# A change to a kernel

A Trainium2 kernel in raw Bass for eight cores. Each change is traced through the code before it is run; then its result is given, and at the end why.

## The inputs

From the reference program:

~~~python
D_MODEL = 2048
BATCH = 8
SEQ = 2048
DEPTH = 2
BRANCH = D_MODEL
HEAD_DIM = 128
FOX_HEADS = BRANCH // HEAD_DIM
DIFF_HEADS = BRANCH // (2 * HEAD_DIM)
DIFF_VDIM = 2 * HEAD_DIM
N_MIXERS = 2
N_FOX = (DEPTH + 1) // 2
N_DIFF = DEPTH // 2
FOX_IN = 4 * BRANCH + FOX_HEADS
DIFF_IN = 4 * BRANCH
NUM_BUCKETS = 32
MAX_DISTANCE = 128
Q_BLOCK = 128
ALPHA = (2 * DEPTH) ** 0.25
BETA = (8 * DEPTH) ** -0.25
LN_EPS = 1e-5
RMS_EPS = 1e-5
kernel_name = 'hybrid_fox_diffattn_deepnorm'
def setup_inputs(seed: int = 0) -> dict:
    key = jax.random.key(seed)
    ks = jax.random.split(key, 13)
    f32 = jnp.float32
    x = jax.random.normal(ks[0], (BATCH, SEQ, D_MODEL), f32)
    fox_w_in = jax.random.normal(ks[1], (N_FOX, D_MODEL, FOX_IN), f32) * D_MODEL ** -0.5
    fox_b_f = jax.random.uniform(ks[2], (N_FOX, FOX_HEADS), f32, minval=1.0, maxval=6.0)
    fox_w_out = jax.random.normal(ks[3], (N_FOX, BRANCH, D_MODEL), f32) * (BRANCH ** -0.5) * BETA
    diff_w_in = jax.random.normal(ks[4], (N_DIFF, D_MODEL, DIFF_IN), f32) * D_MODEL ** -0.5
    diff_lam_q = jax.random.normal(ks[5], (N_DIFF, 2, HEAD_DIM), f32) * 0.1
    diff_lam_k = jax.random.normal(ks[6], (N_DIFF, 2, HEAD_DIM), f32) * 0.1
    diff_subln_g = 1.0 + 0.02 * jax.random.normal(ks[7], (N_DIFF, DIFF_VDIM), f32)
    diff_w_out = jax.random.normal(ks[8], (N_DIFF, BRANCH, D_MODEL), f32) * (BRANCH ** -0.5) * BETA
    rel_bias = jax.random.normal(ks[9], (NUM_BUCKETS, DIFF_HEADS), f32) * 0.5
    ln_g = 1.0 + 0.02 * jax.random.normal(ks[10], (DEPTH, D_MODEL), f32)
    ln_b = 0.02 * jax.random.normal(ks[11], (DEPTH, D_MODEL), f32)
    return {'x': x, 'fox_w_in': fox_w_in, 'fox_b_f': fox_b_f, 'fox_w_out': fox_w_out,
            'diff_w_in': diff_w_in, 'diff_lam_q': diff_lam_q, 'diff_lam_k': diff_lam_k,
            'diff_subln_g': diff_subln_g, 'diff_w_out': diff_w_out, 'rel_bias': rel_bias,
            'ln_g': ln_g, 'ln_b': ln_b}
~~~

## The kernel

This version passes the check below. Parts that the changes do not touch are left out, as marked.

~~~python
import math
from contextlib import ExitStack
import numpy as np
import concourse.bass as bass
import concourse.mybir as mybir
from concourse.bass_utils import run_bass_kernel_spmd
F32 = mybir.dt.float32
BF16 = mybir.dt.bfloat16
AF = mybir.ActivationFunctionType
ALU = mybir.AluOpType
AX = mybir.AxisListType
S = 2048
D = 2048
NB = 16
# ... lines 15 to 18 left out
RMS_EPS = 1e-5
SCALE = 128 ** -0.5
NUM_BUCKETS = 32
MAX_DISTANCE = 128
TOP = 3.0e38
# ... lines 24 to 29 stand in the diff
NGF = 2
HALF = 16416
SLICES = 4
Q, K, V, Z, Y = range(5)
def t5_bucket(n):
    max_exact = NUM_BUCKETS // 2
    if n < max_exact:
        return n
    v = np.log(np.float32(max(n, 1)) / np.float32(max_exact)) / np.float32(math.log(MAX_DISTANCE / max_exact))
# ... lines 39 to 51 stand in the diff
    return close + list(range(2 * I - 1))
# ... lines 53 to 58 stand in the diff
PIECES = []
def add_group(kind, of, index):
# ... lines 61 to 64 left out
        first = [(Q, i) for i in range(6)] + [(K, i) for i in range(6)] + [(Q, 6), (Q, 7), (K, 6), (K, 7)]
# ... lines 66 to 75 left out
FIRST += [add_group(Z, 0, i) for i in range(8)]
for U in range(16):
# ... lines 78 to 84 stand in the diff
            done = upto
    else:
# ... lines 87 to 89 left out
        steps = [[(g, q)] for g in groups for q in range(4)]
# ... lines 91 to 96 stand in the diff
    for t, pieces in enumerate(PIECES[U]):
# ... lines 98 to 101 left out
PROJECTED = []
n_out = {Q: 0, K: 0, Z: 0, Y: 0}
n_made = {False: 0, True: 0}
for kind, of, index in GROUPS:
    counts = K if kind == V else kind
    n_out[counts] += 1
    EVICTED.append((counts, n_out[counts]))
    n_made[kind == Y] += 1
    PROJECTED.append(n_made[kind == Y])
def tile_end(n):
    return max(PROJECTED[GROUP[n % 4, n // 4, i]] for i in range(8))
TURN_X, TURN_G = {}, {}
for b in range(NB):
    y = lambda block, p4: GROUP[Y, 0, 4 * block + p4]
# ... lines 116 to 123 stand in the diff
                if q == 1 and due and due[0][:2] <= (U, t) and g not in TURN_X:
# ... lines 125 to 135 stand in the diff
    while t >= len(PIECES[U]):
# ... lines 137 to 147 stand in the diff
        place(RESIDUAL, U - 2, 40, (0, h))
        place(RESIDUAL, U - 2, 40, (1, h))
# ... lines 150 to 154 left out
        for q, after in enumerate((5, 6, 9, 10)):
# ... lines 156 to 164 left out
def build_program():
    nc = bass.Bass("TRN2", target_bir_lowering=False)
# ... lines 167 to 173 stand in the diff
    w_out = [dram_in("w_out%d" % i, [4, 128, KC * 512]) for i in range(2)]
    w_f = dram_in("w_f", [128, KC * 16])
# ... lines 176 to 182 left out
    escr = nc.dram_tensor("escr", [8, 128, EW], F32).ap()
    x1d = nc.dram_tensor("x1d", [S, D], F32).ap()
    gd = nc.dram_tensor("gd", [NB, 128, D], BF16).ap()
    wo_bf = [nc.dram_tensor("wo_bf%d" % i, [4, 128, KC * 512], BF16).ap() for i in range(2)]
    with ExitStack() as st:
        sb = lambda n, s, d: st.enter_context(nc.sbuf_tensor(n, s, d))
        sem = lambda n: st.enter_context(nc.semaphore(n))
        H = [sb("H%d" % i, [128, HALF], BF16) for i in range(4)]
        W = sb("W", [128, 3, KC, 256], BF16)
# ... lines 192 to 209 stand in the diff
        def x_chunk(li, tc):
            return H[X_HOME[li][tc // 2]][:, tc % 2 * 8192:(tc % 2 + 1) * 8192].rearrange("p (k t) -> p k t", k=KC)
        def x_block(li, b):
            return x_chunk(li, b // 4)[:, :, b % 4 * 128:(b % 4 + 1) * 128]
        def unit_part(U, lo, hi):
            return H[UNIT_HOME[U // 8][U % 2]][:, lo:hi]
        def q_of(U):
            return unit_part(U, 0, 4096).rearrange("p (m t) -> p m t", m=2)
        def k_of(U):
            return unit_part(U, 4096, 8192).rearrange("p (m t) -> p m t", m=2)
# ... lines 220 to 226 stand in the diff
            return H[WO_HOME[li][p4 // 2]][:, p4 % 2 * 8192:(p4 % 2 + 1) * 8192].rearrange("p (k n) -> p k n", k=KC)
# ... lines 228 to 231 left out
        cneg = FD[:, 0:512].bitcast(F32).rearrange("p (b h) -> p b h", b=16)
# ... lines 233 to 243 stand in the diff
        spv = spf.rearrange("p (b h) -> p b h", b=16)
        tot = E[:, 800:1312].bitcast(F32).rearrange("p (b h) -> p b h", b=16)
# ... lines 246 to 249 left out
        prod = E[:, 2848:3360].bitcast(F32)
# ... lines 251 to 267 stand in the diff
        s_wv = sem("w_first_v")
        s_x = [None, None] + [[sem("x%d_part%d" % (c, q)) for q in range(2)] for c in range(2, 4)]
        s_w = [sem("w_slot%d" % i) for i in range(3)]
        s_wz = sem("w_first_z")
# ... lines 272 to 279 left out
        s_eb = [sem("bias_tile%d_in" % i) for i in range(2)]
        s_half, s_ones = sem("half_set"), sem("ones_set")
        s_proj, s_y = sem("group_projected"), sem("y_projected")
        s_out = {Q: sem("q_evicted"), K: sem("kv_evicted"), Z: sem("z_gated"), Y: sem("y_evicted")}
        s_tanh, s_zg = sem("tanh_made"), sem("gain_put_on")
        s_f, s_fadd, s_fexp, s_fln, s_fsum, s_fdve = (sem("forget_projected"), sem("forget_added"), sem("forget_exp"),
                                                      sem("forget_log"), sem("forget_summed"), sem("forget_steps"))
        s_lam, s_lamx, s_brow, s_bexp = sem("lambda_steps"), sem("lambda_exp"), sem("bias_rows"), sem("bias_rows_exp")
        s_fbias = sem("fox_bias_made")
# ... lines 289 to 296 stand in the diff
        s_sq, s_st, s_cen, s_row, s_cast = (sem("row_squares"), sem("row_stats"), sem("row_centred"), sem("row_done"), sem("row_cast"))
        def gst_wait(e, R):
            e.wait_ge(s_gst[R % NGF], 16 * (R // NGF + 1))
        def tensor(e):
# ... lines 301 to 342 left out
            def output(g, quarter):
# ... lines 344 to 353 left out
                if quarter == 3:
                    ins.then_inc(s_y, 1)
            def turn_gated(g, R):
# ... lines 357 to 363 stand in the diff
                                          ident[:])
                ins.then_inc(s_turn, 1)
# ... lines 366 to 408 left out
            def scores(U, t):
                I, m, j = TILES[t]
                G = U * NT + t
                i0 = 2 * I if j <= 2 * I else 2 * I + 1
# ... lines 413 to 419 stand in the diff
                if G >= 2:
# ... lines 421 to 430 stand in the diff
                    e.wait_ge(s_near, NEAR[U, t] + 1)
                else:
# ... lines 433 to 450 stand in the diff
            first_chunks()
            for g in FIRST[8:]:
                kind, _, idx = GROUPS[g]
# ... lines 454 to 461 left out
                if kind == Z and idx == 2:
# ... lines 463 to 474 stand in the diff
                if kind == Q:
                    e.wait_ge(s_proj, PROJECTED[g])
                    e.activation(out=q_of(U)[:, idx % 2, idx // 2 * 512:(idx // 2 + 1) * 512], in_=pb[bank_of(g)],
                                 func=AF.Copy).then_inc(s_out[Q], 1)
                elif kind == Z:
# ... lines 480 to 482 left out
                    if U == 8 and idx == 0:
                        e.wait_ge(s_xtp, 2 * NB)
                    e.activation(out=th[idx % 2], in_=pb[bank_of(g)], func=AF.Tanh, scale=0.5).then_inc(s_tanh, 1)
            def exponential(U, t):
# ... lines 487 to 512 stand in the diff
                if n >= 2:
                    e.wait_ge(s_sq, n - 1)
                e.activation(out=junk_row[li][:, n % 2, :], in_=xres[b % 2][:, p4 * 512:(p4 + 1) * 512], func=AF.Square,
                             accum_out=lnst[:, b % 2 * 16 + 4 + p4:b % 2 * 16 + 5 + p4]).then_inc(s_sq, 1)
# ... lines 517 to 527 left out
            for g in FIRST:
                if GROUPS[g][0] == Z and GROUPS[g][2] == 0:
# ... lines 530 to 534 left out
                    e.activation(out=misc[:, 2:4], in_=misc[:, 0:2], func=AF.Exp).then_inc(s_lamx, 1)
                evict(g)
                if GROUPS[g][0] == Z and GROUPS[g][2] == 2:
                    e.wait_ge(s_brow, 1)
# ... lines 539 to 553 stand in the diff
                        cast_row(b, h)
        def vector(e):
            def evict(g):
# ... lines 557 to 561 left out
                elif kind == V and U < 8:
                    e.wait_ge(s_proj, PROJECTED[g])
                    e.tensor_copy(out=v_fox(U)[:, 2 * idx:2 * idx + 2, :, 0:128],
# ... lines 565 to 571 stand in the diff
                                           scalar=1.0, in1=src, op0=ALU.add, op1=ALU.mult).then_inc(s_out[Z], 1)
# ... lines 573 to 617 left out
            def fox_bias(U):
# ... lines 619 to 621 left out
                for m in range(2):
                    h = 2 * U + m
                    e.tensor_tensor(out=bias2[U % 2][:, m, :, :], in0=cneg[:, :, h:h + 1].to_broadcast([128, 16, 8]),
# ... lines 625 to 651 stand in the diff
                e.wait_ge(s_acc, 2 * R + m + 1)
                if m == 0 and R >= NGT:
                    e.wait_ge(s_turn, R - NGT + 1)
                if m == 0:
                    e.wait_ge(s_out[Z], 8 * U + I + 1)
                e.reciprocal(out=rin[:, c:c + 2], in_=ps[:, 4 + 2 * m:6 + 2 * m, 128]).then_inc(s_rcp, 1)
                e.wait_ge(s_rcp, 2 * R + m + 1)
                for k in range(2):
                    ins = e.scalar_tensor_tensor(out=GT[:, R % NGT, k, m * 128:(m + 1) * 128], in0=pb[4 + 2 * m + k][:, 0:128],
# ... lines 661 to 697 stand in the diff
                    gst_wait(e, R - NGF)
# ... lines 699 to 726 left out
            for g in FIRST:
# ... lines 728 to 732 left out
                if kind == Z and idx == 1:
                    forget_prefix()
# ... lines 735 to 740 stand in the diff
                for t, pieces in enumerate(PIECES[U]):
                    if t == 60 and U < 7:
# ... lines 743 to 765 stand in the diff
                        row_affine(U // 8, b, q)
        def gpsimd(e):
# ... lines 768 to 778 left out
            def cast_w_out(li, q, part):
# ... lines 780 to 795 stand in the diff
                e.wait_ge(s_st, 4 * n + 4)
                e.tensor_single_scalar(out=lnst[:, so + 12:so + 13], in_=lnst[:, so + 12:so + 13], scalar=LN_EPS, op=ALU.add).then_inc(s_leps, 1)
# ... lines 798 to 813 left out
                                in_=x_t[tc, :, q * 4096:(q + 1) * 4096].rearrange("p (k t) -> p k t", t=512)).then_inc(s_x[tc][q], 16)
# ... lines 815 to 820 stand in the diff
            for n in range(4, 7):
                load_w(n)
            e.wait_ge(s_half, 1)
            for U in range(16):
                for t, pieces in enumerate(PIECES[U]):
                    for g, quarter in pieces:
                        kind, of, idx = GROUPS[g]
                        if quarter == 3 and kind != Y and idx == 7:
                            n = 4 * of + kind + 3
                            if n == 33:
                                continue
# ... lines 832 to 841 stand in the diff
            def store_gated(R):
                U, I = R // 8, R % 8
# ... lines 844 to 863 left out
            def store_row(li, b, h):
                e.wait_ge(s_row, 4 * (li * NB + b) + 2 * h + 2)
                dst = x1d if li == 0 else y_out
                e.dma_start(out=dst[b * 128:(b + 1) * 128, h * 1024:(h + 1) * 1024],
# ... lines 868 to 876 stand in the diff
                e.dma_start(out=wo_of(li, p4).rearrange("p k n -> p (k n)"), in_=wo_bf[li][p4]).then_inc(s_wo[p4], 16)
# ... lines 878 to 885 stand in the diff
            e.dma_start(out=ones_f, in_=consts[:, 256:384]).then_inc(s_small[3], 16)
            e.dma_start(out=lqb, in_=lam_q.partition_broadcast(128)).then_inc(s_small[4], 16)
            e.dma_start(out=lkb, in_=lam_k.partition_broadcast(128)).then_inc(s_small[5], 16)
# ... lines 889 to 895 stand in the diff
            e.dma_start(out=escr, in_=bass.AP(erow.tensor, 0, [[EW, 8], [0, 128], [1, EW]])).then_inc(s_es, 16)
            e.wait_ge(s_es, 16)
            load_bias(8)
            load_bias(9)
# ... lines 900 to 908 stand in the diff
                        load_bias(U + 1)
# ... lines 910 to 963 left out
    consts = make_consts()
# ... lines 965 to 967 left out
~~~

## The check

Each version is built for the chip and then run in the instruction-level simulator with its race detector on. The run must end, and the outputs must be finite and agree with the reference within bounds. A version can fail by a data race, a semaphore race, a deadlock, NaN or inf, wrong values, a read of memory that it has not written, or a refusal by the build. The simulator fills memory that was never written with NaN and refuses most reads of bytes that still belong to an earlier tile.

## Change 1, to the kernel above

~~~diff
--- before.py
+++ after.py
@@ -24,6 +24,8 @@
 EW = 383
 LAMBDA_INIT = 0.8 - 0.6 * math.exp(-0.3)
 NT = 144
+NC = 96
+NAT = 4
 LAG = 3
 NPT = 5
 NGT = 2
@@ -39,13 +41,14 @@
     large = max_exact + int(np.float32(v) * np.float32(NUM_BUCKETS - max_exact))
     return min(large, NUM_BUCKETS - 1)
 def make_consts():
-    c = np.zeros((128, 3 * 128 + EW), np.float32)
+    c = np.zeros((128, 4 * 128 + EW), np.float32)
     c[:, 0:128] = np.eye(128, dtype=np.float32)
     c[:, 128:256] = np.triu(np.ones((128, 128), np.float32))
     c[:, 256:384] = 1.0
-    for m in range(127, EW):
-        c[t5_bucket(m - 127), 384 + m] += 1.0
-        c[31, 384 + m] -= 1.0
+    c[:, 384:512] = np.tril(np.ones((128, 128), np.float32))
+    for m in range(256):
+        c[t5_bucket(255 - m), 512 + m] += 1.0
+        c[31, 512 + m] -= 1.0
     return c
 def key_order(I):
     close = [j for j in (2 * I, 2 * I + 1, 2 * I - 1) if j >= 0]
@@ -53,6 +56,18 @@
 TILES = [(I, m, j) for I in range(8) for m in range(2) for j in key_order(I)]
 def row_end(tile):
     return tile[2] == key_order(tile[0])[-1]
+CHUNKS = []
+for i in range(16):
+    near = max(i - 1, 0) * 128
+    for lo, hi in [(near, (i + 1) * 128)] + [(k, min(k + 512, near)) for k in range(0, near, 512)]:
+        CHUNKS += [(i, m, lo, hi - lo) for m in range(2)]
+FIRST_CHUNK = [min(t for t in range(NC) if CHUNKS[t][0] == i) for i in range(16)]
+LAST_CHUNK = [max(t for t in range(NC) if CHUNKS[t][0] == i) for i in range(16)]
+PARTS = [math.ceil((i + 1) / 4) for i in range(16)]
+def p_slot(n):
+    return (n // 16 * 15 + max(n % 16 - 1, 0)) % 2
+def p_last(n):
+    return n - 2 if n % 16 > 2 else n // 16 * 16 + (-2, -2, -1)[n % 16]
 ROW_STEP = [max(t for t in range(NT) if TILES[t][0] == I) + LAG for I in range(8)]
 Y_ORDER = [0, 1, 4, 2, 3, 5, 6, 7] + list(range(8, 64))
 GROUPS = []
@@ -78,7 +93,7 @@
     if U % 8 < 7:
         groups = projection(U + 1, (Q, K, V, Z) if U % 8 < 6 else (Q, K, V))
         pieces = [(g, q) for g in groups for q in range(4)]
-        total, steps, done = NT + LAG, [], 0
+        total, steps, done = NT + LAG if U < 8 else NC, [], 0
         for i in range(total):
             upto = math.ceil((i + 1) * len(pieces) / total)
             steps.append(pieces[done:upto])
@@ -91,6 +106,7 @@
         if U == 15:
             steps += [[] for _ in range(16)]
     PIECES.append(steps)
+GATE_STEP = [LAST_CHUNK[i] + PARTS[i] + 7 for i in range(16)]
 GROUP = {what: g for g, what in enumerate(GROUPS)}
 STEP_END = {}
 for U in range(16):
@@ -116,8 +132,8 @@
     for h, g in enumerate((y(b + 1, 3) if b < 15 else GROUP[Q, 8, 3], y(b + 2, 0) if b < 14 else GROUP[Q, 8, 0 if b == 14 else 4])):
         TURN_X[g] = (b, h)
 for li in range(2):
-    due = [(U, ROW_STEP[I] + (6 if li == 0 else 12), U * 8 + I) for U in range(8 * li, 8 * li + 8) for I in range(8)]
-    due = [(U, t, R) if U % 8 == 7 or t < NT + LAG else (U + 1, t - NT - LAG, R) for U, t, R in due]
+    due = [(U, ROW_STEP[I] + 6 if li == 0 else GATE_STEP[2 * I + 1] + 2, U * 8 + I) for U in range(8 * li, 8 * li + 8) for I in range(8)]
+    due = [(U, t, R) if U % 8 == 7 or t < len(PIECES[U]) else (U + 1, t - len(PIECES[U]), R) for U, t, R in due]
     for U in range(8 * li, 8 * li + 8):
         for t, pieces in enumerate(PIECES[U]):
             for g, q in pieces:
@@ -125,11 +141,16 @@
                     TURN_G[g] = due.pop(0)[2]
     assert not due
 NEAR = {}
-for U in range(16):
+for U in range(8):
     for t, (I, m, j) in enumerate(TILES):
-        if j >= 2 * I - (U >= 8):
+        if j >= 2 * I:
             NEAR[U, t] = len(NEAR)
-FIRST_NEAR = NEAR[8, 0]
+FIRST_NEAR = len(NEAR)
+EXPS = [NT * U if U < 8 else NT * 8 + NC * (U - 8) for U in range(17)]
+for U in range(8, 16):
+    for t, (i, m, lo, _) in enumerate(CHUNKS):
+        if t - FIRST_CHUNK[i] < 2:
+            NEAR[U, t] = len(NEAR)
 def at_step(table, U, t):
     return table[(U, t)] if (U, t) in table else []
 def place(table, U, t, what):
@@ -137,11 +158,24 @@
         t -= len(PIECES[U])
         U += 1
     table.setdefault((U, t), []).append(what)
-SQUARE_HEAD, GATE = {}, {}
+WEIGH, COMBINE, TURN_A, OUT_A, PRODUCT, SQUARE_HEAD, GATE = {}, {}, {}, {}, {}, {}, {}
+PART_END = {}
 SQUARE_ROW, STATS, AFFINE, CAST, STORE, RESIDUAL, LOAD_G = {}, {}, {}, {}, {}, {}, {}
-for R in range(64, 128):
-    place(SQUARE_HEAD, R // 8, ROW_STEP[R % 8] + 3, R)
-    place(GATE, R // 8, ROW_STEP[R % 8] + 7, R)
+parts = 0
+for n in range(128):
+    U, i = 8 + n // 16, n % 16
+    end = LAST_CHUNK[i]
+    place(WEIGH, U, end + 1, n)
+    for c in range(PARTS[i]):
+        what = (n, c, parts)
+        place(COMBINE, U, end + 1 + c, what)
+        place(TURN_A, U, end + 2 + c, what)
+        place(OUT_A, U, end + 3 + c, what)
+        place(PRODUCT, U, end + 4 + c, what)
+        parts += 1
+    PART_END[n] = parts
+    place(SQUARE_HEAD, U, end + 4 + PARTS[i], n)
+    place(GATE, U, GATE_STEP[i], n)
 for li in range(2):
     U = 8 * li + 7
     for h in range(2):
@@ -167,7 +201,7 @@
     dram_in = lambda n, s: nc.dram_tensor(n, s, F32, kind="ExternalInput").ap()
     x_in = dram_in("x", [S, D])
     x_t = dram_in("x_t", [4, 128, KC * 512])
-    consts = dram_in("consts", [128, 3 * 128 + EW])
+    consts = dram_in("consts", [128, 4 * 128 + EW])
     ln_g = dram_in("ln_g", [DEPTH, D])
     ln_b = dram_in("ln_b", [DEPTH, D])
     w_in = [dram_in("w_in%d" % i, [4, 8, 128, KC * 256]) for i in range(2)]
@@ -192,18 +226,20 @@
         E = sb("E", [128, 16384], BF16)
         T4 = sb("T4", [128, 2048], BF16)
         FD = sb("FD", [128, 2048], BF16)
-        OV = sb("OV", [128, 2048], BF16)
-        PT = sb("PT", [128, NPT, 256], BF16)
+        JR = sb("JR", [128, 1024], BF16)
+        PA = sb("PA", [128, 2560], BF16)
         GT = sb("GT", [128, NGT, 2, 256], BF16)
         GF = sb("GF", [128, NGF, 2, 256], BF16)
-        EB = sb("EB", [128, 2, 2, 128], F32)
+        EB = sb("EB", [128, 2, 256], F32)
         gain = sb("gain", [128, 256], F32)
-        junk_head = sb("junk_head", [128, 2, 256], BF16)
         misc = sb("misc", [128, 8], F32)
         rin = sb("rin", [128, 16], F32)
+        hst = sb("hst", [128, 4, 8], F32)
+        lsum = sb("lsum", [128, 2, 2, 5], F32)
         lnst = sb("lnst", [128, 32], F32)
         ident = sb("ident", [128, 128], BF16)
         tri_bf = sb("tri_bf", [128, 128], BF16)
+        tril_bf = sb("tril_bf", [128, 128], BF16)
         ps = st.enter_context(nc.psum_tensor("ps", [128, 8, 512], F32))
         pb = [ps[:, i, :] for i in range(8)]
         X_HOME, UNIT_HOME, WO_HOME = ((0, 1), (1, 3)), ((2, 3), (0, 2)), ((2, 0), (0, 1))
@@ -220,7 +256,7 @@
         def v_fox(U):
             return unit_part(U, 8192, 12320).rearrange("p (b m c) -> p b m c", b=16, m=2)
         def v_diff(U):
-            return unit_part(U, 8192, 12320).rearrange("p (b c) -> p b c", b=16)
+            return unit_part(U, 8192, 12288).rearrange("p (b c) -> p b c", b=16)
         def z_of(U):
             return unit_part(U, 12320, 16416).rearrange("p (b c) -> p b c", b=16)
         def wo_of(li, p4):
@@ -233,11 +269,17 @@
         crefn = FD[:, 512:1024].bitcast(F32).rearrange("p (b h) -> p b h", b=16)
         bias2 = [FD[:, 1024 + k * 512:1536 + k * 512].bitcast(F32).rearrange("p (m j i) -> p m j i", m=2, j=16) for k in range(2)]
         Pf = [FD[:, k * 512:(k + 1) * 512].bitcast(F32) for k in range(2)]
-        o0n = FD[:, 1024:2048].bitcast(F32).rearrange("p (i c) -> p i c", i=2)
-        ov = [OV[:, k * 1024:(k + 1) * 1024].bitcast(F32).rearrange("p (i c) -> p i c", i=2) for k in range(2)]
+        PT = PA[:, 0:NPT * 256].rearrange("p (k c) -> p k c", k=NPT)
+        AT = PA[:, 0:NAT * 512].rearrange("p (k c) -> p k c", k=NAT)
+        junk_head = PA[:, 2048:2560].rearrange("p (k c) -> p k c", k=2)
         lng = E[:, 0:4096].bitcast(F32)
         lnb = E[:, 4096:8192].bitcast(F32)
         xres = [E[:, 8192 + k * 4096:12288 + k * 4096].bitcast(F32) for k in range(2)]
+        LATE = (16 - 1 - 8) * 16 + 9
+        def p_of(n, m):
+            home = H[3][:, 1024:9216] if n >= LATE else E[:, 0:8192]
+            at = (p_slot(n) * 2 + m) * 2048 + (128 if n % 16 == 1 else 0)
+            return home[:, at:at + 128 * (n % 16 + 1)]
         wf = E[:, 0:256].rearrange("p (k h) -> p k h", k=16)
         bfb = E[:, 256:288].bitcast(F32)
         spf = E[:, 288:800].bitcast(F32)
@@ -251,17 +293,18 @@
         oh = E[:, 3360:4126].bitcast(F32)
         er = E[:, 4128:4894].bitcast(F32)
         tbt = E[:, 4896:4912].bitcast(F32)
-        junk_row = [(OV, H[3])[li][:, 0:1024].rearrange("p (k c) -> p k c", k=2) for li in range(2)]
+        junk_row = [(JR, H[3])[li][:, 0:1024].rearrange("p (k c) -> p k c", k=2) for li in range(2)]
         neglam = misc[:, 5:6]
         half = misc[:, 6:8]
         GSLOT = (0, 1)
         gb = [[W[:, GSLOT[li], 8 * k:8 * k + 8, :].rearrange("p a c -> p (a c)").rearrange("p (k t) -> p k t", k=KC)
                for k in range(2)] for li in range(2)]
         turn_g = {k: pb[k][:, 0:256].bitcast(BF16).rearrange("p (b f t) -> p b f t", b=2, f=2) for k in (2, 3)}
+        turn_a = {k: pb[k].bitcast(BF16)[:, 0:512] for k in (4, 5)}
         turn_x = {k: pb[k].bitcast(BF16).rearrange("p (k t) -> p k t", k=8) for k in (2, 3)}
         def bank_of(g):
             return (2 + g) % 8 if g < 8 else 2 + g % 2
-        s_ident, s_tri = sem("ident_in"), sem("tri_in")
+        s_ident, s_tri, s_tril = sem("ident_in"), sem("tri_in"), sem("tril_in")
         s_small = [sem("setup%d_in" % i) for i in range(8)]
         s_x0 = [sem("x0_slice%d" % i) for i in range(SLICES)]
         s_w0 = [sem("w0_slice%d" % i) for i in range(SLICES)]
@@ -289,8 +332,10 @@
         s_ebm = sem("bias_tile_masked")
         s_score, s_exp, s_near = sem("scores_made"), sem("exponentials_made"), sem("near_tile_multiplied")
         s_acc, s_free = sem("map_accumulated"), sem("accumulator_freed")
-        s_rcp, s_rlam, s_ssq, s_eps, s_rstd = (sem("reciprocals_made"), sem("lambda_put_on"), sem("squares_summed"), sem("eps_added"),
-                                               sem("rms_made"))
+        s_rcp = sem("reciprocals_made")
+        s_weigh, s_comb, s_ta, s_oa, s_prod = (sem("maps_weighed"), sem("maps_combined"), sem("difference_transposed"),
+                                               [sem("difference%d_turned_out" % k) for k in range(2)], sem("products_made"))
+        s_ssq, s_eps, s_rstd, s_rg = sem("squares_summed"), sem("eps_added"), sem("rms_made"), sem("rms_over_sum")
         s_gated, s_turn, s_gfm = sem("row_gated"), sem("gated_transposed"), sem("gated_turned_out")
         s_xtp, s_xt = sem("x1_transposed"), sem("x1_turned_out")
         s_leps, s_lnr = sem("row_eps_added"), sem("row_rms_made")
@@ -357,7 +402,7 @@
                 bank_wait(g + 1)
                 if R == 0:
                     e.wait_ge(s_ident, 16)
-                e.wait_ge(s_free if R < 64 else s_gated, 2 * R + 2 if R < 64 else R - 63)
+                e.wait_ge(s_free if R < 64 else s_gated, 2 * R + 2 if R < 64 else 2 * (R - 63))
                 for f in range(2):
                     for k in range(2):
                         ins = e.transpose(turn_g[bank_of(g + 1)][:, k, f, :], GT[:, R % NGT, k, f * 128:(f + 1) * 128],
@@ -413,7 +458,7 @@
                 w = (2 * I + 2 - i0) * 128
                 if t == 0:
                     e.wait_ge(s_out[Q], 8 * (U + 1))
-                    e.wait_ge(s_out[K], 16 * U + 8 if U % 8 else 16 * U + 16)
+                    e.wait_ge(s_out[K], 16 * U + 8 if U else 16)
                     if U == 0:
                         e.wait_ge(s_fdve, 18)
                         e.wait_ge(s_bexp, 1)
@@ -421,10 +466,42 @@
                     e.wait_ge(s_exp, G - 1)
                 e.matmul(pb[t % 2][:, 0:w], lhsT=k_of(U)[:, m, j * 128:(j + 1) * 128], rhs=q_of(U)[:, m, i0 * 128:i0 * 128 + w],
                          start=True, stop=True).then_inc(s_score, 1)
+            def score_chunk(U, t):
+                i, m, lo, w = CHUNKS[t]
+                G = EXPS[U] + t
+                if t == 0:
+                    e.wait_ge(s_out[Q], 8 * (U + 1))
+                    e.wait_ge(s_out[K], 16 * U + 8 if U > 8 else 16 * U + 16)
+                e.wait_ge(s_exp, G - 1)
+                e.matmul(pb[t % 2][:, 0:w], lhsT=q_of(U)[:, m, i * 128:(i + 1) * 128], rhs=k_of(U)[:, m, lo:lo + w],
+                         start=True, stop=True).then_inc(s_score, 1)
+            def turn_difference(n, c, a):
+                e.wait_ge(s_comb, a + 1)
+                if a < 2:
+                    e.wait_ge(s_free, 128)
+                else:
+                    e.wait_ge(s_oa[a % 2], a // 2)
+                for k in range(min(4, n % 16 + 1 - 4 * c)):
+                    ins = e.transpose(turn_a[4 + a % 2][:, k * 128:(k + 1) * 128], p_of(n, 0)[:, (4 * c + k) * 128:(4 * c + k + 1) * 128],
+                                      ident[:])
+                ins.then_inc(s_ta, 1)
+            def product(n, c, a):
+                U, i = 8 + n // 16, n % 16
+                e.wait_ge(s_oa[a % 2], a // 2 + 1)
+                if c == 0:
+                    if i == 0:
+                        e.wait_ge(s_out[K], 16 * (U + 1))
+                    if n < 2:
+                        e.wait_ge(s_free, 128)
+                    else:
+                        e.wait_ge(s_gated, n - 1)
+                for k in range(min(4, i + 1 - 4 * c)):
+                    ins = e.matmul(pb[6 + n % 2][:, 0:256], lhsT=AT[:, a % NAT, k * 128:(k + 1) * 128], rhs=v_diff(U)[:, 4 * c + k, :],
+                                   start=(c == 0 and k == 0), stop=(4 * c + k == i))
+                ins.then_inc(s_prod, 1)
             def values(U, t):
                 I, m, j = TILES[t]
                 G, A = U * NT + t, 2 * (U * 8 + I) + m
-                fox = U < 8
                 i0 = 2 * I if j <= 2 * I else 2 * I + 1
                 first, last = j == key_order(I)[0], row_end(TILES[t])
                 if (U, t) in NEAR:
@@ -433,18 +510,14 @@
                     e.wait_ge(s_exp, G + 1)
                 if t == 0:
                     e.wait_ge(s_out[K], 16 * (U + 1))
-                    if U % 8 < 2:
-                        e.wait_ge(s_ones, U // 8 * 2 + U % 8 + 1)
+                    if U < 2:
+                        e.wait_ge(s_ones, U + 1)
                 if first:
                     if A >= 2:
                         e.wait_ge(s_free, A - 1)
                 for k in range(i0 - 2 * I, 2):
-                    if fox:
-                        out, rhs = pb[4 + 2 * m + k][:, 0:129], v_fox(U)[:, j, m, :]
-                    else:
-                        out, rhs = pb[4 + 2 * m + k][:, 0:257], v_diff(U)[:, j, 0:257]
                     at = 2 * I + k - i0
-                    ins = e.matmul(out, lhsT=PT[:, G % NPT, at * 128:(at + 1) * 128], rhs=rhs, start=first,
+                    ins = e.matmul(pb[4 + 2 * m + k][:, 0:129], lhsT=PT[:, G % NPT, at * 128:(at + 1) * 128], rhs=v_fox(U)[:, j, m, :], start=first,
                                    stop=last or (I == 0 and k == 0))
                 if last:
                     ins.then_inc(s_acc, 1)
@@ -463,12 +536,18 @@
                     bias_rows()
             for U in range(16):
                 for t, pieces in enumerate(PIECES[U]):
-                    if t < NT:
+                    if U < 8 and t < NT:
                         scores(U, t)
+                    elif U >= 8 and t < NC:
+                        score_chunk(U, t)
                     for g, quarter in pieces:
                         piece(g, quarter)
-                    if LAG <= t < NT + LAG:
+                    if U < 8 and LAG <= t < NT + LAG:
                         values(U, t - LAG)
+                    for what in at_step(TURN_A, U, t):
+                        turn_difference(*what)
+                    for what in at_step(PRODUCT, U, t):
+                        product(*what)
         def scalar(e):
             def evict(g):
                 kind, U, idx = GROUPS[g]
@@ -487,26 +566,39 @@
                 I, m, j = TILES[t]
                 G = U * NT + t
                 w = 256 if j <= 2 * I else 128
-                if U < 8 and t == 0:
+                if t == 0:
                     e.wait_ge(s_fbias, 2 * (U + 1))
                 e.wait_ge(s_score, G + 1)
-                if U < 8:
-                    e.activation(out=PT[:, G % NPT, 0:w], in_=pb[t % 2][:, 0:w], func=AF.Exp, bias=bias2[U % 2][:, m, j, I:I + 1],
-                                 scale=SCALE).then_inc(s_exp, 1)
-                elif (U, t) in NEAR:
-                    n = NEAR[U, t]
-                    if n >= FIRST_NEAR + 2:
-                        e.wait_ge(s_near, n - 1)
-                    e.activation(out=Pf[n % 2][:, 0:w], in_=pb[t % 2][:, 0:w], func=AF.Exp, scale=SCALE).then_inc(s_exp, 1)
+                e.activation(out=PT[:, G % NPT, 0:w], in_=pb[t % 2][:, 0:w], func=AF.Exp, bias=bias2[U % 2][:, m, j, I:I + 1],
+                             scale=SCALE).then_inc(s_exp, 1)
+            def exponential_chunk(U, t):
+                i, m, lo, w = CHUNKS[t]
+                n = (U - 8) * 16 + i
+                e.wait_ge(s_score, EXPS[U] + t + 1)
+                if (U, t) in NEAR:
+                    k = NEAR[U, t]
+                    if k >= FIRST_NEAR + 2:
+                        e.wait_ge(s_near, k - 1)
+                    e.activation(out=Pf[k % 2][:, 0:w], in_=pb[t % 2][:, 0:w], func=AF.Exp, scale=SCALE).then_inc(s_exp, 1)
                 else:
-                    e.activation(out=PT[:, G % NPT, 0:w], in_=pb[t % 2][:, 0:w], func=AF.Exp, scale=SCALE).then_inc(s_exp, 1)
-            def square_head(R):
-                e.wait_ge(s_free, 2 * R + 2)
-                for k in range(2):
-                    if R >= 65:
-                        e.wait_ge(s_ssq, 2 * (R - 65) + k + 1)
-                    e.activation(out=junk_head[:, k, :], in_=ov[R % 2][:, k, :], func=AF.Square,
-                                 accum_out=rin[:, R % 2 * 8 + 4 + k:R % 2 * 8 + 5 + k]).then_inc(s_ssq, 1)
+                    if p_last(n) >= 0:
+                        e.wait_ge(s_ta, PART_END[p_last(n)])
+                    if n == LATE:
+                        e.wait_ge(s_proj, PROJECTED[GROUP[Z, 15, 7]])
+                    e.activation(out=p_of(n, m)[:, lo:lo + w], in_=pb[t % 2][:, 0:w], func=AF.Exp, scale=SCALE,
+                                 accum_out=lsum[:, n % 2, m, 1 + lo // 512:2 + lo // 512]).then_inc(s_exp, 1)
+            def difference_out(n, c, a):
+                w = min(512, 128 * (n % 16 + 1) - 512 * c)
+                e.wait_ge(s_ta, a + 1)
+                if a >= NAT:
+                    e.wait_ge(s_prod, a - NAT + 1)
+                e.activation(out=AT[:, a % NAT, 0:w], in_=turn_a[4 + a % 2][:, 0:w], func=AF.Copy).then_inc(s_oa[a % 2], 1)
+            def square_head(n):
+                e.wait_ge(s_prod, PART_END[n])
+                if n >= 2:
+                    e.wait_ge(s_ssq, n - 1)
+                e.activation(out=junk_head[:, n % 2, :], in_=pb[6 + n % 2][:, 0:256], func=AF.Square, scale=hst[:, n % 4, 2:3],
+                             accum_out=hst[:, n % 4, 5:6]).then_inc(s_ssq, 1)
             def square_row(li, b, p4):
                 n = EVICTED[GROUP[Y, li, 4 * b + p4]][1] - 1
                 e.wait_ge(s_out[Y], n + 1)
@@ -539,15 +631,20 @@
                     e.activation(out=er[0:8, :], in_=pb[0][0:8, 0:EW], func=AF.Exp).then_inc(s_bexp, 1)
             for U in range(16):
                 for t, pieces in enumerate(PIECES[U]):
-                    if t < NT:
+                    if U < 8 and t < NT:
                         exponential(U, t)
+                    elif U >= 8 and t < NC:
+                        exponential_chunk(U, t)
                     for g, quarter in pieces:
                         if quarter == 1 and g in TURN_X:
                             turn_rows_out(g, *TURN_X[g])
                         if quarter == 3:
                             evict(g)
-                    for R in at_step(SQUARE_HEAD, U, t):
-                        square_head(R)
+                    for what in at_step(OUT_A, U, t):
+                        if what[2] % 2 == 1:
+                            difference_out(*what)
+                    for n in at_step(SQUARE_HEAD, U, t):
+                        square_head(n)
                     for b, p4 in at_step(SQUARE_ROW, U, t):
                         square_row(U // 8, b, p4)
                     for b, h in at_step(CAST, U, t):
@@ -565,7 +662,7 @@
                                   in_=src.rearrange("p (b m c) -> p b m c", b=2, m=2)).then_inc(s_out[K], 1)
                 elif kind == V:
                     e.wait_ge(s_proj, PROJECTED[g])
-                    e.tensor_copy(out=v_diff(U)[:, 2 * idx:2 * idx + 2, 0:256], in_=src.rearrange("p (b c) -> p b c", b=2)).then_inc(s_out[K], 1)
+                    e.tensor_copy(out=v_diff(U)[:, 2 * idx:2 * idx + 2, :], in_=src.rearrange("p (b c) -> p b c", b=2)).then_inc(s_out[K], 1)
                 elif kind == Z and U < 8:
                     e.wait_ge(s_tanh, EVICTED[g][1])
                     e.scalar_tensor_tensor(out=z_of(U)[:, 2 * idx:2 * idx + 2, :].rearrange("p b c -> p (b c)"), in0=th[idx % 2],
@@ -625,27 +722,44 @@
                                     in1=crefn[:, 0:16:2, h].unsqueeze(1).to_broadcast([128, 16, 8]), op=ALU.subtract).then_inc(s_fbias, 1)
             def mask_bias(U):
                 e.wait_ge(s_eb[U % 2], 16 * ((U - 8) // 2 + 1))
-                e.tensor_tensor(out=EB[:, U % 2, 0, :], in0=EB[:, U % 2, 0, :], in1=tri_bf[:], op=ALU.mult).then_inc(s_ebm, 1)
+                e.tensor_tensor(out=EB[:, U % 2, 128:256], in0=EB[:, U % 2, 128:256], in1=tril_bf[:], op=ALU.mult).then_inc(s_ebm, 1)
             def multiply_near(U, t):
                 I, m, j = TILES[t]
                 G = U * NT + t
                 P = PT[:, G % NPT, :]
                 e.wait_ge(s_exp, G + 1)
-                if U < 8:
-                    e.scalar_tensor_tensor(out=P[:, 0:128], in0=P[:, 0:128], scalar=TOP, in1=tri_bf[:], op0=ALU.min,
-                                           op1=ALU.mult).then_inc(s_near, 1)
-                    return
-                src = Pf[NEAR[U, t] % 2]
-                if j == 2 * I:
-                    e.scalar_tensor_tensor(out=P[:, 0:256], in0=src[:, 0:256], scalar=TOP,
-                                           in1=EB[:, U % 2, :, :].rearrange("p d q -> p (d q)"), op0=ALU.min, op1=ALU.mult).then_inc(s_near, 1)
-                elif j == 2 * I + 1:
-                    e.scalar_tensor_tensor(out=P[:, 0:128], in0=src[:, 0:128], scalar=TOP, in1=EB[:, U % 2, 0, :], op0=ALU.min,
-                                           op1=ALU.mult).then_inc(s_near, 1)
-                else:
-                    e.tensor_copy(out=P[:, 128:256], in_=src[:, 128:256])
-                    e.scalar_tensor_tensor(out=P[:, 0:128], in0=src[:, 0:128], scalar=TOP, in1=EB[:, U % 2, 1, :], op0=ALU.min,
-                                           op1=ALU.mult).then_inc(s_near, 1)
+                e.scalar_tensor_tensor(out=P[:, 0:128], in0=P[:, 0:128], scalar=TOP, in1=tri_bf[:], op0=ALU.min,
+                                       op1=ALU.mult).then_inc(s_near, 1)
+            def multiply_chunk(U, t):
+                i, m, lo, w = CHUNKS[t]
+                n, k = (U - 8) * 16 + i, NEAR[U, t]
+                e.wait_ge(s_exp, EXPS[U] + t + 1)
+                if p_last(n) >= 0:
+                    e.wait_ge(s_ta, PART_END[p_last(n)])
+                if n == LATE:
+                    e.wait_ge(s_proj, PROJECTED[GROUP[Z, 15, 7]])
+                e.scalar_tensor_tensor(out=p_of(n, m)[:, lo:lo + w], in0=Pf[k % 2][:, 0:w], scalar=TOP, in1=EB[:, U % 2, 256 - w:256],
+                                       op0=ALU.min, op1=ALU.mult, accum_out=lsum[:, n % 2, m, 0:1]).then_inc(s_near, 1)
+            def weigh_maps(n):
+                U, i = 8 + n // 16, n % 16
+                h = lambda k, l: hst[:, n % 4, k:l]
+                e.wait_ge(s_exp, EXPS[U] + LAST_CHUNK[i] + 1)
+                e.wait_ge(s_near, NEAR[U, FIRST_CHUNK[i] + 1] + 1)
+                e.reduce_sum(out=h(0, 2), in_=lsum[:, n % 2, :, 0:1 + math.ceil(max(i - 1, 0) / 4)], axis=AX.X).then_inc(s_weigh, 1)
+                e.wait_ge(s_weigh, 3 * n + 1)
+                e.reciprocal(out=h(2, 4), in_=h(0, 2)).then_inc(s_weigh, 1)
+                e.wait_ge(s_weigh, 3 * n + 2)
+                e.scalar_tensor_tensor(out=h(4, 5), in0=h(0, 1), scalar=neglam, in1=h(3, 4), op0=ALU.mult, op1=ALU.mult).then_inc(s_weigh, 1)
+                e.wait_ge(s_weigh, 3 * n + 3)
+            def combine(n, c, a):
+                P = [p_of(n, m)[:, 512 * c:min(512 * (c + 1), 128 * (n % 16 + 1))] for m in range(2)]
+                e.scalar_tensor_tensor(out=P[0], in0=P[1], scalar=hst[:, n % 4, 4:5], in1=P[0], op0=ALU.mult, op1=ALU.add).then_inc(s_comb, 1)
+            def difference_out(n, c, a):
+                w = min(512, 128 * (n % 16 + 1) - 512 * c)
+                e.wait_ge(s_ta, a + 1)
+                if a >= NAT:
+                    e.wait_ge(s_prod, a - NAT + 1)
+                e.tensor_copy(out=AT[:, a % NAT, 0:w], in_=turn_a[4 + a % 2][:, 0:w]).then_inc(s_oa[a % 2], 1)
             def fox_final(U, I, m):
                 R = U * 8 + I
                 c = R % 2 * 8 + m * 2
@@ -661,37 +775,14 @@
                                                  scalar=rin[:, c + k:c + k + 1], in1=z_of(U)[:, 2 * I + k, m * 128:(m + 1) * 128],
                                                  op0=ALU.mult, op1=ALU.mult)
                 ins.then_inc(s_free, 1)
-            def diff_first_map(R):
-                c = R % 2 * 8
-                e.wait_ge(s_acc, 2 * R + 1)
-                e.reciprocal(out=rin[:, c:c + 2], in_=ps[:, 4:6, 256]).then_inc(s_rcp, 1)
-                e.wait_ge(s_rcp, 2 * R + 1)
-                e.tensor_scalar_mul(out=o0n[:, 0, :], in0=pb[4][:, 0:256], scalar1=rin[:, c:c + 1])
-                e.tensor_scalar_mul(out=o0n[:, 1, :], in0=pb[5][:, 0:256], scalar1=rin[:, c + 1:c + 2]).then_inc(s_free, 1)
-            def diff_second_map(R):
-                c = R % 2 * 8
-                e.wait_ge(s_acc, 2 * R + 2)
-                e.reciprocal(out=rin[:, c + 2:c + 4], in_=ps[:, 6:8, 256]).then_inc(s_rcp, 1)
-                e.wait_ge(s_rcp, 2 * R + 2)
-                e.tensor_scalar_mul(out=rin[:, c + 2:c + 4], in0=rin[:, c + 2:c + 4], scalar1=neglam).then_inc(s_rlam, 1)
-                e.wait_ge(s_rlam, R - 63)
-                e.wait_ge(s_free, 2 * R + 1)
-                if R >= 66:
-                    e.wait_ge(s_gated, R - 65)
-                e.scalar_tensor_tensor(out=ov[R % 2][:, 0, :], in0=pb[6][:, 0:256], scalar=rin[:, c + 2:c + 3], in1=o0n[:, 0, :],
-                                       op0=ALU.mult, op1=ALU.add)
-                e.scalar_tensor_tensor(out=ov[R % 2][:, 1, :], in0=pb[7][:, 0:256], scalar=rin[:, c + 3:c + 4], in1=o0n[:, 1, :],
-                                       op0=ALU.mult, op1=ALU.add).then_inc(s_free, 1)
-            def diff_gate(R):
-                U, I, c = R // 8, R % 8, R % 2 * 8
-                e.wait_ge(s_turn, R - NGT + 1)
-                e.wait_ge(s_out[Z], 8 * U + I + 1)
-                e.wait_ge(s_free, 2 * R + 2)
-                e.wait_ge(s_rstd, R - 63)
-                e.scalar_tensor_tensor(out=GT[:, R % NGT, 0, :], in0=ov[R % 2][:, 0, :], scalar=rin[:, c + 4:c + 5],
-                                       in1=z_of(U)[:, 2 * I, :], op0=ALU.mult, op1=ALU.mult)
-                e.scalar_tensor_tensor(out=GT[:, R % NGT, 1, :], in0=ov[R % 2][:, 1, :], scalar=rin[:, c + 5:c + 6],
-                                       in1=z_of(U)[:, 2 * I + 1, :], op0=ALU.mult, op1=ALU.mult).then_inc(s_gated, 1)
+            def diff_gate(n):
+                U, i, R = 8 + n // 16, n % 16, 64 + n // 2
+                if i % 2 == 0:
+                    e.wait_ge(s_turn, R - NGT + 1)
+                    e.wait_ge(s_out[Z], 8 * U + i // 2 + 1)
+                e.wait_ge(s_rg, n + 1)
+                e.scalar_tensor_tensor(out=GT[:, R % NGT, i % 2, :], in0=pb[6 + n % 2][:, 0:256], scalar=hst[:, n % 4, 6:7],
+                                       in1=z_of(U)[:, i, :], op0=ALU.mult, op1=ALU.mult).then_inc(s_gated, 1)
             def turn_out(g, R):
                 e.wait_ge(s_turn, R + 1)
                 if R >= NGF:
@@ -735,6 +826,7 @@
                     lambda_value()
             fox_bias(0)
             e.wait_ge(s_tri, 16)
+            e.wait_ge(s_tril, 16)
             for U in range(16):
                 if U >= 8:
                     e.wait_ge(s_ebm, U - 7)
@@ -743,23 +835,27 @@
                         fox_bias(U + 1)
                     elif t == 60 and U < 15:
                         mask_bias(U + 1)
-                    if (U, t) in NEAR:
+                    for n in at_step(WEIGH, U, t):
+                        weigh_maps(n)
+                    for what in at_step(COMBINE, U, t):
+                        combine(*what)
+                    for what in at_step(OUT_A, U, t):
+                        if what[2] % 2 == 0:
+                            difference_out(*what)
+                    if (U, t) in NEAR and U < 8:
                         multiply_near(U, t)
+                    elif (U, t) in NEAR:
+                        multiply_chunk(U, t)
                     for g, quarter in pieces:
                         if quarter == 1 and g in TURN_G:
                             turn_out(g, TURN_G[g])
                         if quarter == 3:
                             evict(g)
-                    if LAG <= t < NT + LAG and row_end(TILES[t - LAG]):
+                    if U < 8 and LAG <= t < NT + LAG and row_end(TILES[t - LAG]):
                         I, m, _ = TILES[t - LAG]
-                        if U < 8:
-                            fox_final(U, I, m)
-                        elif m == 0:
-                            diff_first_map(U * 8 + I)
-                        else:
-                            diff_second_map(U * 8 + I)
-                    for R in at_step(GATE, U, t):
-                        diff_gate(R)
+                        fox_final(U, I, m)
+                    for n in at_step(GATE, U, t):
+                        diff_gate(n)
                     for b in at_step(STATS, U, t):
                         row_stats(U // 8, b)
                     for b, q in at_step(AFFINE, U, t):
@@ -780,16 +876,15 @@
                 cols = slice(part * 2048, (part + 1) * 2048)
                 e.dma_start(out=wo_bf[li][q, :, cols], in_=w_out[li][q, :, cols]).then_inc(s_woc[li][q], 16)
             def set_ones(U):
-                if U < 8:
-                    e.memset(v_fox(U)[:, :, :, 128:129], 2.0).then_inc(s_ones, 1)
-                else:
-                    e.memset(v_diff(U)[:, :, 256:257], 1.0).then_inc(s_ones, 1)
-            def rms(R):
-                c = R % 2 * 8 + 4
-                e.wait_ge(s_ssq, 2 * (R - 63))
-                e.tensor_single_scalar(out=rin[:, c:c + 2], in_=rin[:, c:c + 2], scalar=256.0 * RMS_EPS, op=ALU.add).then_inc(s_eps, 1)
-                e.wait_ge(s_eps, R - 63)
-                e.tensor_tensor(out=rin[:, c:c + 2], in0=rin[:, c:c + 2], in1=half, op=ALU.pow).then_inc(s_rstd, 1)
+                e.memset(v_fox(U)[:, :, :, 128:129], 2.0).then_inc(s_ones, 1)
+            def rms(n):
+                h = lambda k: hst[:, n % 4, k:k + 1]
+                e.wait_ge(s_ssq, n + 1)
+                e.tensor_single_scalar(out=h(5), in_=h(5), scalar=256.0 * RMS_EPS, op=ALU.add).then_inc(s_eps, 1)
+                e.wait_ge(s_eps, n + 1)
+                e.tensor_tensor(out=h(7), in0=h(5), in1=half[:, 0:1], op=ALU.pow).then_inc(s_rstd, 1)
+                e.wait_ge(s_rstd, n + 1)
+                e.tensor_tensor(out=h(6), in0=h(7), in1=h(2), op=ALU.mult).then_inc(s_rg, 1)
             def row_rms(li, b):
                 n = li * NB + b
                 so = b % 2 * 16
@@ -815,6 +910,7 @@
             load_w(3)
             e.dma_start(out=tri_bf[:], in_=consts[:, 128:256]).then_inc(s_tri, 16)
             e.dma_start(out=ident[:], in_=consts[:, 0:128]).then_inc(s_ident, 16)
+            e.dma_start(out=tril_bf[:], in_=consts[:, 384:512]).then_inc(s_tril, 16)
             e.memset(half, -0.5).then_inc(s_half, 1)
             set_ones(0)
             set_ones(1)
@@ -832,10 +928,8 @@
                             load_w(n)
                         if quarter == 3 and kind == Y and of == 0 and idx == 63:
                             load_w(33)
-                            set_ones(8)
-                            set_ones(9)
-                    for R in at_step(SQUARE_HEAD, U, t):
-                        rms(R)
+                    for n in at_step(SQUARE_HEAD, U, t):
+                        rms(n)
                     for b in at_step(STATS, U, t):
                         row_rms(U // 8, b)
         def sync(e):
@@ -868,9 +962,9 @@
                             in_=xres[b % 2][:, h * 1024:(h + 1) * 1024]).then_inc(s_xo[b % 2][h], 16)
             def load_w_out(li, p4):
                 if p4 == 0:
-                    e.wait_ge(s_exp, (8 * li + 7) * NT)
+                    e.wait_ge(s_exp, EXPS[8 * li + 7])
                 elif p4 == 1:
-                    e.wait_ge(s_gated if li else s_free, 56 if li else 2 * 56)
+                    e.wait_ge(s_gated if li else s_free, 2 * 56)
                 else:
                     e.wait_ge(s_proj, PROJECTED[GROUP[Z, 8 * li + 7, 3]])
                 e.wait_ge(s_woc[li][p4], 4 * 16)
@@ -878,8 +972,8 @@
             def load_bias(U):
                 if U >= 10:
                     e.wait_ge(s_near, NEAR[U - 1, 0])
-                src = bass.AP(escr.tensor, (U - 8) * 128 * EW + 127, [[EW - 1, 128], [128, 2], [1, 128]])
-                e.dma_start(out=EB[:, U % 2, :, :], in_=src).then_inc(s_eb[U % 2], 16)
+                src = bass.AP(escr.tensor, (U - 8) * 128 * EW + 127, [[EW - 1, 128], [1, 256]])
+                e.dma_start(out=EB[:, U % 2, :], in_=src).then_inc(s_eb[U % 2], 16)
             e.wait_ge(s_wv, 2 * 16)
             e.dma_start(out=bfb, in_=b_f.partition_broadcast(128)).then_inc(s_small[1], 16)
             e.dma_start(out=tri_f, in_=consts[:, 128:256]).then_inc(s_small[2], 16)
@@ -889,7 +983,7 @@
             e.wait_ge(s_small[5], 16)
             e.dma_start(out=gain[:, :], in_=subln_g.partition_broadcast(128)).then_inc(s_small[5], 16)
             e.dma_start(out=tbt[0:32, :], in_=rel_bias).then_inc(s_small[6], 16)
-            e.dma_start(out=oh[0:32, :], in_=consts[0:32, 384:384 + EW]).then_inc(s_small[7], 16)
+            e.dma_start(out=oh[0:32, :], in_=consts[0:32, 512:512 + EW]).then_inc(s_small[7], 16)
             e.wait_ge(s_bexp, 1)
             e.dma_start(out=erow, in_=er[0:8, :]).then_inc(s_er, 16)
             e.wait_ge(s_er, 16)
@@ -900,9 +994,9 @@
             for U in range(16):
                 li = U // 8
                 for t, pieces in enumerate(PIECES[U]):
-                    if U % 8 == 5 and t == 20:
+                    if (U, t) in ((5, 20), (15, 42)):
                         if li == 1:
-                            e.wait_ge(s_row, 4 * NB)
+                            e.wait_ge(s_ta, PART_END[LATE - 1])
                         e.dma_start(out=lng, in_=ln_g[li:li + 1, :].partition_broadcast(128)).then_inc(s_lng, 16)
                         e.dma_start(out=lnb, in_=ln_b[li:li + 1, :].partition_broadcast(128)).then_inc(s_lnb, 16)
                     if U >= 9 and U < 15 and t == 6:
~~~

### Trace

1. Diff in order.
- Constants: `NC = 96`, `NAT = 4`. `consts` gains a tril block at 384:512, and the bucket rows move to 512.
- `CHUNKS`, `FIRST_CHUNK`, `LAST_CHUNK`, `PARTS`, `p_slot`, `p_last` describe query-major score chunks for U >= 8.
- Steps per unit for U = 8..14 fall from 147 to `NC`. `GATE_STEP` and `EXPS` are added, and `due`, `NEAR` are rebuilt.
- Tables WEIGH, COMBINE, TURN_A, OUT_A, PRODUCT, SQUARE_HEAD, GATE are placed by `n` (128 query blocks) and spill into the next unit.
- Buffers: OV, PT and junk_head become JR and PA (PT, AT and junk_head views). EB is flattened; `hst`, `lsum`, `tril_bf` are added. P lives in E[0:8192], or in H[3][1024:9216] from `LATE`. `turn_a` uses banks 4 and 5, products use 6 and 7.
- Semaphores: s_weigh, s_comb, s_ta, s_oa[2], s_prod, s_rg and s_tril are new; s_rlam goes; s_ssq, s_eps, s_rstd, s_gated now count per `n`.
- Tensor, scalar, vector, gpsimd and sync loops use the new tables; the `lng` load moves to (15, 42).

2. Chunk count. Block i gives 1 near chunk plus ceil((i-1)/4) far ones, times two maps. Far counts: 0,0, then 1 for i=2..5, 2 for 6..9, 3 for 10..13, 4 for 14,15, which sum to 32. Total (16+32)*2 = 96, equal to `NC`. `LAST_CHUNK`: i=0 gives 1, i=1 gives 3, i=14 gives 85, i=15 gives 95.

3. Space. OV 4096 + PT 2560 + junk_head 1024 = 7680 B leave. JR 2048 + PA 5120 + hst 128 + lsum 80 + tril_bf 256 = 7632 B enter. EB keeps its 2048 B. The total does not grow.

4. Does AT overwrite live PT bytes? AT covers PA[0:2048], PT PA[0:1280]. The first `difference_out` waits s_ta >= 1, and that transpose waits `e.wait_ge(s_free, 128)`, after the last fox row is read out of PSUM, hence after every PT read. Closed. junk_head at 2048:2560 is apart from AT.

5. P slot reuse. i=0 and i=1 share a slot at offsets 0 and 128; i=3 takes it again and waits PART_END[n-2], block 1. Block 16 has slot parity 15, as block 14 has parity 13, and `p_last(16)` = 14. Block 18 has parity 16, as block 15 has 14, and `p_last(18)` = 15. The slots agree.

6. `lsum` columns. The highest far lo is 1536, so 1+3 = 4, inside 5. `weigh_maps` reads 1+ceil((i-1)/4) columns, all of them written. For n=18 the far write goes to lsum[0,m,1], while `weigh_maps(16)` reads only column 0, so no overlap exists.

7. P in E[0:8192] against `lng`/`lnb` of layer 0. The exponentials of U=8 follow s_score, which follows `s_out[Q]` for unit 8, projected from x1 rows that exist only after the affine steps. Going back, the load at (15, 42) waits `PART_END[LATE - 1]`, block 120; later blocks write H[3], after `s_proj` of Z,15,7. Ordered by these lines.

8. Operands. Transposes write bf16 into bf16 views, products give 256 fp32 columns, within a bank. `multiply_chunk` reads Pf and EB from SBUF. The GpSimd operands in `rms` are all in `hst` or `misc`, so no PSUM operand reaches that engine. No refusal follows.

9. First trips in U=8. n=0: WEIGH step 2, COMBINE 2, TURN_A 3, OUT_A 4, PRODUCT 5, SQUARE_HEAD 1+4+1 = 6, GATE 1+1+7 = 9. n=1: SQUARE_HEAD 8, GATE 11. n=2: 12 and 15. Inside a unit the order rises with n, and `rms(0)` finds s_ssq 1, s_eps 1, s_rstd 1. These trips run.

10. Does the order also rise across a unit boundary? n=15 has end 95 and PARTS 4. SQUARE_HEAD is at 95+4+4 = 103; len(PIECES[8]) = 96, so `place` puts it at (9, 7). n=16 has end 1 and PARTS 1, so SQUARE_HEAD is at (9, 6). Block 16 therefore comes before block 15. n=14 is at 85+4+4 = 93 in U=8. GATE also crosses: n=15 at 106 becomes (9, 10), n=16 at (9, 9).

11. The parts near the boundary. PARTS sum to 40 per unit, so n=15 owns parts 36..39 and n=16 part 40. Vector combines 36, 37, 38, 40, 39; tensor turns 36, 37, 38, 40, 39. `turn_difference` for 40 waits s_comb >= 41, reached at vector step 3 because combine 39 has no wait of its own, and s_oa[0] >= 20, reached after out(38) at vector step 4, which needs s_ta >= 39. Then s_ta = 40. out(40) waits 41, given by turn(39) at tensor step 4, which needs s_oa[1] >= 19, from out(37). This passes. Product 40 comes at tensor step 5 and 39 at step 6, so s_prod reaches 41.

12. Scalar at (9, 6): `square_head(16)` waits s_prod >= PART_END[16] = 41 and s_ssq >= 15, both met by blocks 0..14 and the products. Then `square_head(15)` at (9, 7) needs s_prod >= 40 and s_ssq >= 14. s_ssq becomes 17.

13. GpSimd at (9, 6): `rms(16)` waits `e.wait_ge(s_ssq, n + 1)`, that is 17, met after both squares. It adds epsilon with `.then_inc(s_eps, 1)`. Blocks 0..14 gave 15 increments, so s_eps is 16. The next line is `e.wait_ge(s_eps, n + 1)`, 17. The only remaining increment before block 17 is in `rms(15)`, at (9, 7) on the same queue, behind this wait. Is another producer of s_eps printed? The row path uses `s_leps`; none is seen. GpSimd stops for good.

14. Consequence: s_rg stays at 15. Vector's `diff_gate(16)` at (9, 9) waits s_rg >= 17 and stops, s_gated stays at 15, and `product(17, ...)`, which waits s_gated >= 16, stops tensor. The Trainium skill's hang page names an unsatisfiable set of semaphore waits as a usual cause of a kernel hang; this is one.

15. Could something fail sooner? scalar's out(39) waits only s_ta >= 40, which turn(40) meets first. Scalar has by then passed the exponential of step 5, whose s_score follows turn(39) in tensor order; the skill's PSUM page says matmuls complete in program order. That closes it, less firmly than the others.

16. Ranking: the s_eps wait holds on every schedule, being counts in one queue; step 15 is only a remote possibility of a race. The forecast is a hang early in unit 9.

Verdict before the run: it deadlocks (chance of passing: 3 in 100).

### Result

The version deadlocked.

~~~text
DeadlockException: Deadlock detected!
simulate(): machine quiescent with 5 timeline(s) still parked — deadlock:
  Core 0: PE waits for DVE, DVE waits for ACT, ACT waits for PE.
  Core 0: PE is stuck at I-17054 (EventSemaphore, just before kernel.py:499): row_gated (Sem196) is 15 and must be >= 16. DVE I-37455 (TensorScalarPtr, kernel.py:784) would add 1, but comes 9 instructions after I-37446, where DVE is stuck; 112 more instructions would add to it.
  Core 0: DVE is stuck at I-37446 (EventSemaphore, just before kernel.py:741): exponentials_made (Sem181) is 1256 and must be >= 1257. ACT I-31189 (Activation, kernel.py:582) would add 1, but comes 2 instructions after I-31187, where ACT is stuck; 663 more instructions would add to it.
  Core 0: ACT is stuck at I-31187 (EventSemaphore, just before kernel.py:582): scores_made (Sem180) is 1256 and must be >= 1257. PE I-17058 (Matmult, kernel.py:476) would add 1, but comes 4 instructions after I-17054, where PE is stuck; 663 more instructions would add to it.
  Core 0: PL is stuck at I-41450 (EventSemaphore, just before kernel.py:885): eps_added (Sem193) is 16 and must be >= 17. PL I-41455 (TensorScalarPtr, kernel.py:883) would add 1, but comes 5 instructions after this wait, on the same engine; 111 more instructions would add to it.
  Core 0: SP is stuck at I-42624 (EventSemaphore, just before kernel.py:940): gated_turned_out (Sem198) is 71 and must be >= 72. DVE I-37477 (TensorCopy, kernel.py:790) would add 1, but comes 31 instructions after I-37446, where DVE is stuck; 56 more instructions would add to it.
~~~

## Trying a fix

Steps 10 to 13 found GpSimd's wait: `eps_added` is 16, needs 17. The PE, DVE and ACT lines show a second cycle. PE is in `product(17, ...)`, bank 7, needing `row_gated` 16. `diff_gate(15)` stands at 95+4+7 = 106, step (9, 10), but that product at (9, 7). `EXPS[9]` is 1248, so DVE's 1257 is `multiply_chunk(9, 8)`; ACT needs score 1257 too, behind PE. The shortened unit, `NC`, set off both. A repair can order every table by `n`, parts 39 and 40 included, since `s_ta` and `s_prod` are counts, and put gate 15 no later than product 17. Delaying blocks 0 and 1 by one step and gating block 15 two steps sooner does both; delaying product 17 beyond gate 15 alone would leave the inversions.

~~~diff
--- before.py
+++ after.py
@@ -165,5 +165,5 @@
 for n in range(128):
     U, i = 8 + n // 16, n % 16
-    end = LAST_CHUNK[i]
+    end = LAST_CHUNK[i] + (i < 2)
     place(WEIGH, U, end + 1, n)
     for c in range(PARTS[i]):
@@ -176,5 +176,5 @@
     PART_END[n] = parts
     place(SQUARE_HEAD, U, end + 4 + PARTS[i], n)
-    place(GATE, U, GATE_STEP[i], n)
+    place(GATE, U, GATE_STEP[i] - (2 if i == 15 else 0), n)
 for li in range(2):
     U = 8 * li + 7
~~~

Turns 39 and 40 now share step 4 in order, products step 6, squares step 7; gates 15 and 16 take steps 8 and 9. Product 17 sits at step 8, after score 8, so DVE can reach gate 15. Turn 41 at step 6 still precedes the slot wait of block 19 at step 8, and `weigh_maps(16)` at step 3 precedes the `lsum` rewrite at step 4. No space changes. The tight same-step wait and later faults hidden until now remain the risk. Chance of passing: 77 in 100.

The patched version passed the check.

The pass confirms that both waits now end. The patch cures: order follows `n`, and vector reaches gate 15 after needing only score 8, which tensor issues before its wait in `product(17, ...)`. It gives up one step of lead for blocks 0 and 1 of every unit from 8 on, and two of the three steps between square 15 and gate 15. No run tested either hunk alone, and the patched version was not run on a chip. The check found no other fault.

## Why change 1 failed

The rule comes from the code: a wait whose increment lies behind it, on its own queue or around a cycle of engines, never ends. The GpSimd wait breaks it on one queue, the product's wait around three engines, and each would stop the kernel without the other.

Before the change a unit from 8 to 14 had 147 steps, row end plus 3 for the square and plus 7 for the gate, the same for each row. Offsets that are equal keep the order across a unit boundary. The change adds `PARTS[i]`, 4 for the last block and 1 for the first, whose chunks end only two steps later, and so turns the order round. The old accumulators were also released by the vector engine at the row's end through `s_free`, not at the gate.

A chip would hang too; the Trainium skill's page on hangs lists unsatisfiable semaphore waits as a cause.

The trace in hindsight. The verdict was right. Step 13 found one deciding wait: eps_added at 16 against 17 is printed exactly. Step 14 is false in "Vector's `diff_gate(16)` at (9, 9) waits s_rg >= 17 and stops" and in drawing product 17's stop from it: vector stopped before that gate, at step 8, in `multiply_chunk`. Tensor's stop comes from the place of the gates, not from s_rg: the next two on vector's queue, 16 at step 9 and 15 at step 10, both stand behind its wait at step 8. So an independent cycle went unseen. Steps 11 and 12 hold as counts. In the patched version turn 39 itself brings s_ta to 40, so step 15's doubt no longer arises.

To carry over. When staged work is spilled across a loop boundary and waits count completions, list the order of the last block before the boundary and the first blocks after it on each engine, and check that no buffer's release stands behind a wait for work that comes only after another engine's wait for that release.
